# A change to a kernel

A Trainium2 kernel in raw Bass. Each change is traced through the code before it is run; then its result is given, and at the end why.

## The inputs

From the reference program:

~~~python
D_MODEL = 1024
BATCH = 1
SEQ = 256
DEPTH = 1
DEC_BATCH = 8
DEC_SEQ = 1
PAST_LEN = 2048
PAGE_SIZE = 128
HEAD_DIM = 64
D_RWKV = D_MODEL
N_HEADS = D_RWKV // HEAD_DIM
D_DECAY_LORA = 64
D_AAA_LORA = 64
D_GATE_LORA = 128
GN_EPS = 64e-5
D_CONV = D_MODEL
CONV_WIDTH = 31
LN_EPS = 1e-5
N_EXPERTS = 64
N_GROUPS = 8
TOPK_GROUPS = 4
TOP_K = 8
D_EXPERT = 256
D_SHARED = 256
ROUTED_SCALE = 2.5
MOE_BLOCK = 256
RMS_EPS = 1e-6
O_R = 0
O_K = O_R + D_RWKV
O_V = O_K + D_RWKV
O_W = O_V + D_RWKV
O_A = O_W + D_DECAY_LORA
O_G = O_A + D_AAA_LORA
C_RWKV = O_G + D_GATE_LORA
O_GLU = C_RWKV
O_MIX = O_GLU + 2 * D_CONV
C_IN = O_MIX + 2 * D_MODEL
kernel_name = 'rwkv7_conformer_conv_moe_hybrid_step'
~~~

The reference program's inputs, by name, type and shape:

~~~text
x_prompt: float32 [1, 256, 1024]
x_sample: float32 [8, 1, 1024]
state_wkv: float32 [1, 8, 16, 64, 64]
state_shift: float32 [1, 8, 1024]
state_conv: float32 [1, 8, 30, 1024]
norm1_g: float32 [1, 1024]
w_in: float32 [1, 1024, 7424]
mu_shift: float32 [1, 3328]
w0: float32 [1, 1024]
w_decay_up: float32 [1, 64, 1024]
a0: float32 [1, 1024]
a_up: float32 [1, 64, 1024]
g_up: float32 [1, 128, 1024]
k_k: float32 [1, 1024]
k_a: float32 [1, 1024]
r_k: float32 [1, 16, 64]
gn_g: float32 [1, 1024]
gn_b: float32 [1, 1024]
conv_w: float32 [1, 31, 1024]
conv_b: float32 [1, 1024]
cln_g: float32 [1, 1024]
cln_b: float32 [1, 1024]
w_out: float32 [1, 1024, 1024]
norm2_g: float32 [1, 1024]
w_router: float32 [1, 1024, 64]
e_bias: float32 [1, 64]
w_gate: float32 [1, 64, 1024, 256]
w_up: float32 [1, 64, 1024, 256]
w_down: float32 [1, 64, 256, 1024]
ws_gate: float32 [1, 1024, 256]
ws_up: float32 [1, 1024, 256]
ws_down: float32 [1, 256, 1024]
normf_g: float32 [1024]
~~~

## The kernel

This version passes the check below. Parts that the changes do not touch are left out, as marked.

~~~python
import numpy as np
from contextlib import ExitStack
import concourse.bass as bass
from concourse import mybir
F32 = mybir.dt.float32
U32 = mybir.dt.uint32
I32 = mybir.dt.int32
ALU = mybir.AluOpType
ACT = mybir.ActivationFunctionType
AX = mybir.AxisListType
D = 1024
NP = 256
NS = 8
NT = NP + NS
NCOL = NP + 2 * NS
KT = D // 128
NG = 4
CH = 64
NCH = NP // CH
NU = 2 * NCH
CW = 31
NE, FE = 64, 256
SLOTS = 64
MAXPASS = (NT + SLOTS - 1) // SLOTS
GN_EPS, LN_EPS, RMS_EPS = 64e-5, 1e-5, 1e-6
EXP_M05 = float(np.exp(-0.5))
LEVELS = (2, 4, 8, 16, 32)
C_R, C_K, C_V, C_LORA = 0, D, 2 * D, 3 * D
C_GLU_A = 3 * D + 256
C_GLU_B = C_GLU_A + D
C_MIX_A = C_GLU_A + 2 * D
C_MIX_B = C_MIX_A + D
GROUP_SECTIONS = (C_R, C_K, C_V, C_GLU_B, C_GLU_A, C_MIX_A, C_MIX_B)
NSEC = len(GROUP_SECTIONS)
NZ = 2 * NSEC
VECS = ('mu_shift', 'w0', 'a0', 'k_k', 'k_a', 'r_k', 'gn_g', 'gn_b', 'conv_b', 'cln_g', 'cln_b')
VROWS = {'mu_shift': 26}
# ... lines 38 to 41 left out
NVEC = _n
def constants():
# ... lines 44 to 60 left out
    parts['lower_group'] = np.tile((g[None, :] < g[:, None]).reshape(1, 64), (128, 1))
    parts['slot'] = np.tile(np.arange(SLOTS * MAXPASS)[None, :], (128, 1))
# ... lines 63 to 75 left out
CONST_ARRAY, CONST_OFF = constants()
NCONST = CONST_ARRAY.shape[1]
def layer_step(nc, A, out, stop=9):
    ctx = ExitStack()
    with ctx:
        def sb(name, shape, dt=F32):
            return ctx.enter_context(nc.sbuf_tensor(name, shape, dt))
        def sem(name):
            return ctx.enter_context(nc.semaphore(name))
        class Arena:
            def __init__(self, base, start, end):
                self.base, self.at, self.end = base, start, end
            def take(self, *dims):
                n = int(np.prod(dims))
                ap = self.base[:, self.at:self.at + n]
                self.at += n
                assert self.at <= self.end, (self.at, self.end)
                names = 'abcd'[:len(dims)]
                if len(dims) > 1:
                    ap = ap.rearrange(f"p ({' '.join(names)}) -> p {' '.join(names)}",
                                      **{names[i]: dims[i] for i in range(len(dims))})
                return ap
        TOTAL = 53200
# ... lines 99 to 101 left out
        K = {k: const[:, a:b] for k, (a, b) in CONST_OFF.items()}
        ident = K['ident']
        xrow = keep.take(3, D)
        grow = keep.take(D)
        VC = keep.take(NVEC)
        omu = keep.take(26)
        oka = keep.take(KT)
        CWT = keep.take(KT, CW)
        stat = keep.take(16)
        front0 = keep.at
        F = Arena(big, front0, TOTAL)
        C = F.take(KT, NCOL)
        GB = F.take(KT, NCOL)
        MA = F.take(KT, NCOL)
        after_groups0 = F.at
        xT = F.take(KT, NCOL)
        NW = 2
# ... lines 119 to 121 left out
        TW = F.take(NCOL)
        SG = F.take(NCOL)
        zs = F.take(2, NCOL + 1)
        LZ = F.take(3, 2, NCOL)
        DC = F.take(2, NCOL)
        AA = F.take(2, NCOL)
        G = F.take(2, NCOL)
        SB = F.take(2, NCOL)
        GA = F.take(2, NCOL)
        KK = F.take(2, NCOL)
        SQ = F.take(2, NCOL)
        INV = F.take(2, NCOL)
        O = F.take(2, NCOL)
        PP = F.take(2, NCH, CH + 1)
        IP = F.take(2, NCH, CH)
        UU = F.take(2, CW - 1 + NCOL)
        AR = F.take(NU, 2, CH)
        BP = F.take(NU, CH)
        KP = F.take(NU, CH)
# ... lines 141 to 150 left out
        QS = F.take(2, 6, NS)
        QR = F.take(256)
        QV = F.take(6, CH)
        SM = F.take(16, CH)
        SMT = F.take(16, CH)
        SA = F.take(16)
        OS = F.take(16)
        OR = F.take(256)
        SCR = F.take(2, 256)
        SCB = F.take(2, NS, CW)
        SCT = F.take(NS, CW)
        UR = F.take(256)
        QVV = F.take(16)
        SCR8 = F.take(NS)
        zero1 = F.take(1)
        VD = SMT.rearrange("p a b -> p (a b)").rearrange("p (u r n) -> p u r n", u=NU, r=2)
# ... lines 167 to 172 left out
        CD = P2.take(KT, NCOL)
        CS = P2.take(KT, NCOL)
        lnr = P2.take(NCOL)
        hrow_x = P2.take(3, D)
        qd = [nc.dram_tensor(f"qd{g}", (48, 256), F32).ap() for g in range(NG)]
        od = [nc.dram_tensor(f"od{g}", (128, 16), F32).ap() for g in range(NG)]
        ps = [ctx.enter_context(nc.psum_tensor(f"bank{i}", [128, 512], F32)) for i in range(8)]
        ZP, B = ps[0:2], ps[2:8]
# ... lines 181 to 190 left out
        S = {n: sem(n) for n in names}
# ... lines 192 to 195 left out
        def counted(eng):
            cnt = {}
            def note(ins, name):
                cnt[name] = cnt.get(name, 0) + 1
                ins.then_inc(S[name], 1)
            def link(ins, name):
                note(ins, name)
                eng.wait_ge(S[name], cnt[name])
            return note, link
        def wait(eng, name, k):
            if k > 0:
                eng.wait_ge(S[name], k)
        def z_kind(n):
            if n == 0:
                return 'dve'
            if n == 1:
                return 'dve'
            i = (n - 2) % NZ
            return 'act' if i in (6, 7) or i >= 10 else 'dve'
        def z_wait_free(eng, n):
            if n >= 2:
                kind = z_kind(n - 2)
                eng.wait_ge(S[f'z_free_{kind}'], sum(z_kind(m) == kind for m in range(n - 1)))
        vcol = lambda name, j: VC[:, VOFF[name] + j:VOFF[name] + j + 1]
        mucol = lambda i: VC[:, VOFF['mu_shift'] + i:VOFF['mu_shift'] + i + 1]
        w_in = A['w_in'][0].rearrange("(k p) c -> p k c", p=128)
        halves = ((0, 64), (64, 128))
        PASS = NE * SLOTS
        yrows = nc.dram_tensor("yrows", (MAXPASS * PASS, D), F32).ap()
        NSLOT = 4
        ring0 = TOTAL - NSLOT * 3 * 2048
        assert P2.at <= ring0, (P2.at, ring0)
        E = Arena(big, front0, ring0)
        x2p = E.take(3, D)
# ... lines 230 to 240 left out
        NEP = NE + 4
# ... lines 242 to 244 left out
        OH = [E.take(3, SLOTS) for _ in range(2)]
        code, code8, gate8 = E.take(3, NE), E.take(3, 8), E.take(3, 8)
        rowf, rowu = E.take(3, 8), E.take(3, 8).bitcast(U32)
        E8 = E.take(8, NE)
        xeT = [E.take(KT, SLOTS) for _ in range(2)]
        hsg = E.take(2 * SLOTS)
        hT = [E.take(2, SLOTS) for _ in range(2)]
        ye = [E.take(D) for _ in range(4)]
        slot_w = []
        for i in range(NSLOT):
            W_ = Arena(big, ring0 + i * 6144, ring0 + (i + 1) * 6144)
            slot_w.append((W_.take(KT, FE), W_.take(KT, FE), W_.take(2, D)))
        back = big[:, ring0:ring0 + 24 * D].rearrange("p (t j d) -> p t j d", t=3, j=8)
        ps_x, ps_h, ps_y = (ps[0], ps[1]), (ps[2], ps[3]), ((ps[4], ps[5]), (ps[6], ps[7]))
        for n in """wg_in wu_in wd_in""".split():
            for i in range(NSLOT):
                S[f'{n}{i}'] = sem(f'{n}{i}')
        for i in range(4):
            S[f'y_out{i}'] = sem(f'y_out{i}')
        for i in range(5):
            S[f'back_in{i}'] = sem(f'back_in{i}')
        for n in """
          gx_mm ov_out code_ready sum_ready ov_pe ov_act ov_dve sc_ready2 hsg_ready grow_in wr_in h2_ready
          h2std_ready x2_ready x2t_mm x2t_ready rt_mm sc_ready mk_ready pos_mm cnt_ready shg_mm shs_ready
          shh_ready shd_mm shy_ready oh_ready xet_ready h_mm sig_ready ht_ready yx_mm ye_act ye_dve ov_w
          fin_std fin_ready fin_out sp_own rout_ready
        """.split():
            S[n] = sem(n)
        def load_item(sp, part, slot, src):
            dst = slot_w[slot][part]
            if part < 2:
                ap = src.rearrange("(p k) f -> p k f", k=KT)
            else:
                ap = src.rearrange("(j p) d -> p j d", p=128)
            sp.dma_start(dst, ap).then_inc(S[('wg_in', 'wu_in', 'wd_in')[part] + str(slot)], 16)
        def expert_w(part, e):
            name = ('w_gate', 'w_up', 'w_down')[part]
            if isinstance(e, int):
                return A[name][0, e]
            return A[name][0, bass.ds(e, 1)].rearrange("a r c -> (a r) c")
        def moe_sp(sp):
# ... lines 286 to 292 left out
            for e in range(3):
                for part in range(3):
                    load_item(sp, part, e + 1, expert_w(part, e))
            sp.wait_ge(S['x2_ready'], 3)
            sp.dma_start(grow, A['normf_g'].rearrange("(a d) -> a d", a=1).partition_broadcast(128)) \
              .then_inc(S['grow_in'], 16)
            sp.wait_ge(S['shg_mm'], 4)
            load_item(sp, 0, 0, expert_w(0, 3))
            load_item(sp, 1, 0, expert_w(1, 3))
            sp.wait_ge(S['shy_ready'], 6)
            load_item(sp, 2, 0, expert_w(2, 3))
            with sp.Fori(1, NE // 4) as i:
# ... lines 305 to 313 left out
            for c in range(1, MAXPASS):
                with sp.If(count > SLOTS * c):
                    if c == 1:
                        sp.wait_ge(S['yx_mm'], NE)
                    with sp.Fori(0, NE) as e:
                        n = (c - 1) * NE + e
                        if c == 1:
                            with sp.If(e > 0):
                                sp.wait_ge(S['ov_pe'], 3 * n)
                                sp.sem_inc(S['sp_own'], 1)
                        else:
                            sp.wait_ge(S['ov_pe'], 3 * n)
                        for part, name in enumerate(('w_gate', 'w_up', 'w_down')):
                            ap = expert_w(part, e)
                            ap = (ap.rearrange("(p k) f -> p k f", k=KT) if part < 2
                                  else ap.rearrange("(j p) d -> p j d", p=128))
                            sp.dma_start(slot_w[0][part], ap).then_inc(S['ov_w'], 16)
            sp.wait_ge(S['fin_ready'], 3)
            sp.dma_start(out['y_p'][0].rearrange("(t p) d -> p t d", p=128), xrow[:, 0:2, :]).then_inc(S['fin_out'], 16)
            sp.dma_start(out['y_s'][:, 0, :], xrow[0:NS, 2, :]).then_inc(S['fin_out'], 16)
            sp.wait_ge(S['fin_out'], 32)
        TAIL = (0, 2, 1)
        def tile_rows(t):
            return 128 if t < 2 else NS
        def moe_pe(pe, note, mm):
# ... lines 339 to 354 left out
            sw = slot_w[0]
            for j in range(2):
                for part in range(2):
                    if j == 0:
                        pe.wait_ge(S[('wg_in0', 'wu_in0')[part]], 16)
                    for k in range(KT):
                        ins = mm(ps[2 * part + j][:, 0:NT], sw[part][:, k, 128 * j:128 * j + 128], x2T[:, k, :],
                                 k == 0, k == KT - 1)
                    note(ins, 'shg_mm')
            pe.wait_ge(S['mk_ready'], 1)
            for t in range(3):
                for s in range(t + 1):
# ... lines 367 to 373 left out
            for n, (t, h) in enumerate((t, h) for t in range(3) for h in range(2)):
# ... lines 375 to 379 left out
                note(ins, 'shd_mm')
            pe.wait_ge(S['rout_ready'], 1)
            pe.wait_ge(S['shy_ready'], 6)
            def gather_rows(bank, oh):
                for k in range(KT):
                    for t in range(3):
                        r = tile_rows(t)
                        ins = mm(bank[:, SLOTS * k:SLOTS * k + SLOTS], x2p[0:r, t, 128 * k:128 * k + 128],
                                 oh[0:r, t, :], t == 0, t == 2)
                return ins
            def collect(e, b):
                pe.wait_ge(S['oh_ready'], e + 1)
                if not (isinstance(e, int) and e < 2):
                    pe.wait_ge(S['xet_ready'], e - 1)
                note(gather_rows(ps_x[b % 2], OH[b % 2]), 'gx_mm')
            def gate_up(e, i, b):
                s = (b + 1) % 4
                turns = i + (2 if b == 3 else 1)
                pe.wait_ge(S['xet_ready'], e + 1)
                if not (isinstance(e, int) and e < 2):
                    pe.wait_ge(S['ht_ready'], e - 1)
                for part in range(2):
                    pe.wait_ge(S[('wg_in', 'wu_in')[part] + str(s)], 16 * turns)
                    for j in range(2):
                        c = SLOTS * (2 * part + j)
                        for k in range(KT):
                            ins = mm(ps_h[b % 2][:, c:c + SLOTS], slot_w[s][part][:, k, 128 * j:128 * j + 128],
                                     xeT[b % 2][:, k, :], k == 0, k == KT - 1)
                note(ins, 'h_mm')
            def down(e, i, b):
                s = (b + 1) % 4
                turns = i + (2 if b == 3 else 1)
                pe.wait_ge(S['ht_ready'], e + 1)
                pe.wait_ge(S[f'wd_in{s}'], 16 * turns)
                if not (isinstance(e, int) and e < 2):
                    pe.wait_ge(S['ye_act'], e - 1)
                    pe.wait_ge(S['ye_dve'], e - 1)
                for h in range(2):
                    for j in range(2):
                        ins = mm(ps_y[b % 2][h][0:SLOTS, :], hT[b % 2][:, j, :], slot_w[s][2][:, j, 512 * h:512 * h + 512],
                                 j == 0, j == 1)
                note(ins, 'yx_mm')
            def four(i):
                for b in range(4):
                    e = 4 * i + b
                    collect(e + 1, b + 1)
                    gate_up(e, i, b)
                    if b:
                        down(e - 1, i, b - 1)
                    elif not isinstance(i, int):
                        down(e - 1, i - 1, 3)
            collect(0, 0)
            four(0)
            with pe.Fori(1, NE // 4) as i:
                four(i)
            down(NE - 1, NE // 4 - 1, 3)
            pe.wait_ge(S['cnt_ready'], 1)
            count = pe.value_load(cnti[0:1, 0:1])
            for c in range(1, MAXPASS):
                with pe.If(count > SLOTS * c):
                    if c == 1:
                        pe.wait_ge(S['ye_act'], NE)
                        pe.wait_ge(S['ye_dve'], NE)
                    with pe.Fori(0, NE) as e:
                        n = (c - 1) * NE + e + 1
                        pe.wait_ge(S['ov_dve'], 4 * n - 3)
                        gather_rows(ps_x[0], OH[0]).then_inc(S['ov_pe'], 1)
                        pe.wait_ge(S['ov_act'], 3 * n - 2)
                        pe.wait_ge(S['ov_w'], 48 * n)
                        for part in range(2):
                            for j in range(2):
                                cc = SLOTS * (2 * part + j)
                                for k in range(KT):
                                    ins = mm(ps_h[0][:, cc:cc + SLOTS], slot_w[0][part][:, k, 128 * j:128 * j + 128],
                                             xeT[0][:, k, :], k == 0, k == KT - 1)
                        ins.then_inc(S['ov_pe'], 1)
                        pe.wait_ge(S['ov_dve'], 4 * n - 1)
                        for h in range(2):
                            for j in range(2):
                                ins = mm(ps_y[0][h][0:SLOTS, :], hT[0][:, j, :],
                                         slot_w[0][2][:, j, 512 * h:512 * h + 512], j == 0, j == 1)
                        ins.then_inc(S['ov_pe'], 1)
        def moe_act(act, note, link, fn):
            for t in range(3):
# ... lines 464 to 479 left out
            for j in range(2):
                act.wait_ge(S['shg_mm'], 2 * j + 1)
                note(fn(sgs[:, j, :], ps[j][:, 0:NT], ACT.Sigmoid), 'shs_ready')
            def turned(e, b):
                act.wait_ge(S['gx_mm'], e + 1)
                if not (isinstance(e, int) and e < 2):
                    act.wait_ge(S['h_mm'], e - 1)
                note(fn(xeT[b % 2].rearrange("p k n -> p (k n)"), ps_x[b % 2][:, 0:KT * SLOTS], ACT.Copy), 'xet_ready')
            def sigma(e, b):
                act.wait_ge(S['h_mm'], e + 1)
                if not (isinstance(e, int) and e < 1):
                    act.wait_ge(S['ht_ready'], e)
                note(fn(hsg, ps_h[b % 2][:, 0:2 * SLOTS], ACT.Sigmoid), 'sig_ready')
            def store(e, b, turns):
                act.wait_ge(S['yx_mm'], e + 1)
                if not (isinstance(turns, int) and turns < 1):
                    act.wait_ge(S[f'y_out{b % 4}'], 16 * turns)
                note(fn(ye[b % 4][0:SLOTS, 0:512], ps_y[b % 2][0][0:SLOTS, :], ACT.Copy), 'ye_act')
                act.wait_ge(S['ye_act'], e + 1)
                act.wait_ge(S['ye_dve'], e + 1)
                act.dma_start(yrows[bass.ds(e * SLOTS, SLOTS), :], ye[b % 4][0:SLOTS, :]) \
                    .then_inc(S[f'y_out{b % 4}'], 16)
            def four(i):
                for b in range(4):
                    e = 4 * i + b
                    turned(e + 1, b + 1)
                    sigma(e, b)
                    if b:
                        store(e - 1, b - 1, i)
                    elif not isinstance(i, int):
                        store(e - 1, 3, i - 1)
            turned(0, 0)
            four(0)
            with act.Fori(1, NE // 4) as i:
                four(i)
            store(NE - 1, 3, NE // 4 - 1)
            act.wait_ge(S['cnt_ready'], 1)
            count = act.value_load(cnti[0:1, 0:1])
            for c in range(1, MAXPASS):
                with act.If(count > SLOTS * c):
                    if c == 1:
                        act.wait_ge(S['y_out0'], 16 * (NE // 4))
                    with act.Fori(0, NE) as e:
                        n = (c - 1) * NE + e + 1
                        act.wait_ge(S['ov_pe'], 3 * n - 2)
                        fn(xeT[0].rearrange("p k n -> p (k n)"), ps_x[0][:, 0:KT * SLOTS], ACT.Copy) \
                            .then_inc(S['ov_act'], 1)
                        act.wait_ge(S['ov_pe'], 3 * n - 1)
                        fn(hsg, ps_h[0][:, 0:2 * SLOTS], ACT.Sigmoid).then_inc(S['ov_act'], 1)
                        act.wait_ge(S['ov_pe'], 3 * n)
                        fn(ye[0][0:SLOTS, 0:512], ps_y[0][0][0:SLOTS, :], ACT.Copy).then_inc(S['ov_act'], 1)
                        act.wait_ge(S['ov_act'], 3 * n)
                        act.wait_ge(S['ov_dve'], 4 * n)
                        act.dma_start(yrows[bass.ds(e * SLOTS + PASS * c, SLOTS), :], ye[0][0:SLOTS, :]) \
                            .then_inc(S['ov_out'], 16)
                        act.wait_ge(S['ov_out'], 16 * n)
            for n, t in enumerate(TAIL):
                r = tile_rows(t)
# ... lines 538 to 541 left out
        def moe_dve(dve, note, link, v):
            M, AD = ALU.mult, ALU.add
# ... lines 544 to 603 left out
            link(v.tensor_copy(cnti, cntf), 'cnt_ready')
            def onehot(e, b):
                if not (isinstance(e, int) and e < 2):
                    dve.wait_ge(S['gx_mm'], e - 1)
                col = posm[:, :, e:e + 1] if isinstance(e, int) else posm[:, :, bass.ds(e, 1)]
                note(v.tensor_tensor(OH[b % 2], K['slot'][:, 0:SLOTS].unsqueeze(1).broadcast_to([128, 3, SLOTS]),
                                     col.broadcast_to([128, 3, SLOTS]), ALU.is_equal), 'oh_ready')
            onehot(0, 0)
            onehot(1, 1)
            for j in range(2):
                dve.wait_ge(S['shs_ready'], j + 1)
                link(v.tensor_tensor(sgs[:, j, :], sgs[:, j, :], ps[j][:, 0:NT], M), chain)
                dve.wait_ge(S['shg_mm'], 2 * j + 2)
                note(v.tensor_tensor(hsh[:, j, :], sgs[:, j, :], ps[2 + j][:, 0:NT], M), 'shh_ready')
            for n, (t, h) in enumerate((t, h) for t in range(3) for h in range(2)):
# ... lines 619 to 621 left out
                note(v.tensor_tensor(x, x, ps[(4, 5, 6, 1, 2, 3)[n]][0:r, :], AD), 'shy_ready')
            def hidden(e, b):
                dve.wait_ge(S['sig_ready'], e + 1)
                if not (isinstance(e, int) and e < 2):
                    dve.wait_ge(S['yx_mm'], e - 1)
                note(v.tensor_tensor(hsg, hsg, ps_h[b % 2][:, 0:2 * SLOTS], M), 'hsg_ready')
                dve.wait_ge(S['hsg_ready'], e + 1)
                note(v.tensor_tensor(hT[b % 2].rearrange("p j n -> p (j n)"), hsg,
                                     ps_h[b % 2][:, 2 * SLOTS:4 * SLOTS], M), 'ht_ready')
            def take(e, b, turns):
                dve.wait_ge(S['yx_mm'], e + 1)
                if not (isinstance(turns, int) and turns < 1):
                    dve.wait_ge(S[f'y_out{b % 4}'], 16 * turns)
                note(v.tensor_copy(ye[b % 4][0:SLOTS, 512:1024], ps_y[b % 2][1][0:SLOTS, :]), 'ye_dve')
            def four(i):
                for b in range(4):
                    e = 4 * i + b
                    onehot(e + 2, b + 2)
                    hidden(e, b)
                    if b:
                        take(e - 1, b - 1, i)
                    elif not isinstance(i, int):
                        take(e - 1, 3, i - 1)
            four(0)
            for t in range(3):
                link(v.tensor_scalar(code[:, t, :], K['slot'][:, 0:NE], float(SLOTS), 1.0, M, AD), chain)
            link(v.tensor_tensor(code, code, posm[:, :, 0:NE], AD), chain)
# ... lines 649 to 657 left out
                link(v.tensor_reduce(gate8[:, t, :], E8, AX.X, AD), chain)
            link(v.tensor_scalar(rowf, code8, -1.0, None, AD), chain)
            link(v.tensor_copy(rowu, rowf), 'code_ready')
            with dve.Fori(1, NE // 4) as i:
                four(i)
            take(NE - 1, 3, NE // 4 - 1)
            count = dve.value_load(cnti[0:1, 0:1])
            for c in range(1, MAXPASS):
                with dve.If(count > SLOTS * c):
                    if c == 1:
                        dve.wait_ge(S['gx_mm'], NE + 1)
                        dve.wait_ge(S['y_out0'], 16 * (NE // 4))
                    with dve.Fori(0, NE) as e:
                        n = (c - 1) * NE + e + 1
                        v.tensor_tensor(OH[0], K['slot'][:, SLOTS * c:SLOTS * c + SLOTS].unsqueeze(1)
                                        .broadcast_to([128, 3, SLOTS]),
                                        posm[:, :, bass.ds(e, 1)].broadcast_to([128, 3, SLOTS]),
                                        ALU.is_equal).then_inc(S['ov_dve'], 1)
                        dve.wait_ge(S['ov_act'], 3 * n - 1)
                        v.tensor_tensor(hsg, hsg, ps_h[0][:, 0:2 * SLOTS], M).then_inc(S['ov_dve'], 1)
                        dve.wait_ge(S['ov_dve'], 4 * n - 2)
                        v.tensor_tensor(hT[0].rearrange("p j n -> p (j n)"), hsg, ps_h[0][:, 2 * SLOTS:4 * SLOTS], M) \
                            .then_inc(S['ov_dve'], 1)
                        dve.wait_ge(S['ov_pe'], 3 * n)
                        v.tensor_copy(ye[0][0:SLOTS, 512:1024], ps_y[0][1][0:SLOTS, :]).then_inc(S['ov_dve'], 1)
                        dve.wait_ge(S['ov_out'], 16 * n)
            dve.wait_ge(S['grow_in'], 32)
            q = 0
            def finish(n, t):
                r = tile_rows(t)
                dve.wait_ge(S['fin_std'], n + 1)
                link(v.reciprocal(stat[0:r, 6 + t:7 + t], stat[0:r, 3 + t:4 + t]), chain)
                note(v.scalar_tensor_tensor(out=xrow[0:r, t, :], in0=xrow[0:r, t, :], scalar=stat[0:r, 6 + t:7 + t],
                                            in1=grow[0:r, :], op0=M, op1=M), 'fin_ready')
# ... lines 692 to 700 left out
                    finish(n - 1, TAIL[n - 1])
            finish(2, TAIL[2])
        def moe_pool(pool):
            pool.wait_ge(S['code_ready'], 1)
            for b in range(4):
                pool.wait_ge(S[f'y_out{b}'], 16 * (NE // 4))
            pool.wait_ge(S['cnt_ready'], 1)
            count = pool.value_load(cnti[0:1, 0:1])
            for c in range(MAXPASS):
                with pool.If(count > SLOTS * c):
                    with pool.If(count < SLOTS * (c + 1) + 1):
                        if c:
                            pool.wait_ge(S['ov_out'], 16 * NE * c)
                        q = -1
                        for t in TAIL:
                            r = tile_rows(t)
                            for j in range(8):
                                if j == 0 or (j == 4 and t < 2):
                                    q += 1
                                pool.indirect_dma_start(
                                    out=back[0:r, t, j, :], out_offset=None, in_=yrows[0:PASS * (c + 1), :],
                                    in_offset=bass.IndirectOffsetOnAxis(ap=rowu[0:r, t, j:j + 1], axis=0)) \
                                    .then_inc(S[f'back_in{q}'], 16)
# ... lines 724 to 764 left out
            def mm(out_, lhsT, rhs, start=True, stop=True):
                return nc.tensor.matmul(out_, lhsT=lhsT, rhs=rhs, start=start, stop=stop)
# ... lines 767 to 788 left out
            def z_tile(n):
                q = n // 2
                if n % 2 == 0:
                    pe.wait_ge(win_in[q % NW], 16 * (q // NW + 1))
                z_wait_free(pe, n)
                for k in range(KT):
                    ins = mm(ZP[n % 2][:, 0:NCOL], wring[q % NW][:, k, 128 * (n % 2):128 * (n % 2) + 128],
                             xT[:, k, :], k == 0, k == KT - 1)
                note(ins, 'zt_mm')
# ... lines 798 to 805 left out
                def ring_bank():
                    i = ring[0]
                    ring[0] += 1
                    wait(pe, 'tr_free', i - 2)
                    return B[(1, 4, 5)[i % 3]]
# ... lines 811 to 847 left out
                def tr_units(src, h):
                    bank = ring_bank()
                    for u in range(4 * h, 4 * h + 4):
                        ins = nc.tensor.transpose(bank[:, 128 * (u % 4):128 * (u % 4) + 128], src[:, u, :], ident)
                    note(ins, 'tr_mm')
                def tr_v(p):
                    bank = ring_bank()
                    for c in range(NCH):
                        ins = nc.tensor.transpose(
                            bank[:, 128 * c:128 * c + 128],
                            VD[:, NCH * p + c, :, :].rearrange("p r n -> p (r n)"), ident)
                    note(ins, 'tr_mm')
                def tr_samples():
                    bank = ring_bank()
                    for p in range(2):
                        ins = nc.tensor.transpose(bank[0:48, 128 * p:128 * p + 128],
                                                  QS[:, p, :, :].rearrange("p q s -> p (q s)"), ident)
                    note(ins, 'tr_mm')
                def tr_conv_state():
                    pe.wait_ge(scr_in, 16 * (g + 1))
                    bank = ring_bank()
                    for p in range(2):
                        for h in range(2):
                            ins = nc.tensor.transpose(bank[:, 240 * p + 120 * h:240 * p + 120 * h + 120],
                                                      SCR[0:120, h, 128 * p:128 * p + 128], ident[0:120, 0:120])
                    note(ins, 'tr_mm')
                def tr_new_conv():
                    bank = ring_bank()
                    for p in range(2):
                        ins = nc.tensor.transpose(bank[0:46, 128 * p:128 * p + 128], UU[:, p, 256:302], ident)
                    note(ins, 'tr_mm')
# ... lines 879 to 986 left out
            def fn(out_, in_, f, **kw):
                return nc.scalar.activation(out_, in_, f, **kw)
# ... lines 989 to 1012 left out
            def shift_part(n, i):
                act.wait_ge(S['zt_mm'], n + 1)
                note(fn(zs[:, n % 2, 1:NCOL + 1], ZP[n % 2][:, 0:NCOL], ACT.Copy, scale=mucol(i)), 'zs_ready')
# ... lines 1016 to 1025 left out
                def from_ring():
                    i = ring[0]
                    ring[0] += 1
                    act.wait_ge(S['tr_mm'], i + 1)
                    return B[(1, 4, 5)[i % 3]]
# ... lines 1031 to 1050 left out
                def gate_tile(i):
                    act.wait_ge(S['zt_mm'], z0 + i + 1)
                    dst = GA[:, i - 10, :] if i < 12 else GB[:, 2 * g + i - 12, :]
                    note(fn(dst, ZP[(z0 + i) % 2][:, 0:NCOL], ACT.Sigmoid), 'z_free_act')
                def copy_units(dst, h):
                    b = from_ring()
                    note(fn(dst[:, 4 * h:4 * h + 4, :].rearrange("p u n -> p (u n)"), b[:, :], ACT.Copy), 'tr_free')
                def copy_v(p):
                    b = from_ring()
                    bu = b[:, :].rearrange("p (u n) -> p u n", u=NCH)
                    for lo, hi in halves:
                        nc.scalar.activation(V_bd[lo:hi, NCH * p:NCH * p + NCH, lo:hi], bu[lo:hi, :, lo:hi], ACT.Copy)
                    fn(V_st[0:64, NCH * p:NCH * p + NCH, :], bu[0:64, :, 0:64], ACT.Copy)
                    note(fn(V_st[64:128, NCH * p:NCH * p + NCH, :], bu[64:128, :, 64:128], ACT.Copy), 'tr_free')
                def copy_samples():
                    b = from_ring()
                    wait(act, 'qv_sent', 16 * g)
                    note(fn(QR[0:48, :], b[0:48, 0:256], ACT.Copy), 'tr_free')
                def copy_conv_state():
                    b = from_ring()
                    for p in range(2):
                        ins = fn(SCB[:, p, :, 0:CW - 1],
                                 b[:, 240 * p:240 * p + 240].rearrange("p (s w) -> p s w", s=NS), ACT.Copy)
                    note(ins, 'tr_free')
                def copy_new_conv():
                    b = from_ring()
                    wait(act, 'conv_out', 32 * g)
                    note(fn(UR[0:46, :], b[0:46, 0:256], ACT.Copy), 'tr_free')
# ... lines 1079 to 1122 left out
        def _(dve):
            note, link = counted(dve)
            v = nc.vector
            M, AD, SU = ALU.mult, ALU.add, ALU.subtract
# ... lines 1127 to 1143 left out
            def shifted(n, i, dst):
                dve.wait_ge(S['zs_ready'], (n if n < 2 else 2 + 6 * ((n - 2) // NZ) + (n - 2) % NZ) + 1)
                note(v.scalar_tensor_tensor(out=dst, in0=ZP[n % 2][:, 0:NCOL], scalar=omu[:, i:i + 1],
                                            in1=zs[:, n % 2, 0:NCOL], op0=M, op1=AD), 'z_free_dve')
# ... lines 1148 to 1150 left out
            for g in range(NG):
# ... lines 1152 to 1159 left out
                R_, K_, V_ = LZ[:, 0], LZ[:, 1], LZ[:, 2]
# ... lines 1161 to 1223 left out
                def taps():
                    for w in range(CW):
                        for p in range(2):
                            acc, u = C[:, 2 * g + p, 0:NP], UU[:, p, w:w + NP]
                            cw = CWT[:, 2 * g + p, w:w + 1]
                            if w:
                                dve.wait_ge(S['tap'], 62 * g + 2 * w + p - 1)
                            if w == 0:
                                note(v.tensor_scalar(acc, u, cw, col('conv_b', p), M, AD), 'tap')
                            else:
                                note(v.scalar_tensor_tensor(out=acc, in0=u, scalar=cw, in1=acc, op0=M, op1=AD), 'tap')
                            yield
                tap = taps()
                def some_taps(n):
                    for _ in range(n):
                        next(tap, None)
# ... lines 1240 to 1424 left out
_INS = ['x_prompt', 'x_sample', 'state_wkv', 'state_shift', 'state_conv', 'norm1_g', 'w_in', 'mu_shift', 'w0',
# ... lines 1426 to 1428 left out
_OUTS = [('y_p', (1, NP, D)), ('y_s', (NS, 1, D)), ('wkv_p', (1, 1, 16, CH, CH)), ('shift_p', (1, 1, D)),
         ('conv_p', (1, 1, CW - 1, D)), ('wkv_s', (1, NS, 16, CH, CH)), ('shift_s', (1, NS, D)),
         ('conv_s', (1, NS, CW - 1, D))]
def kernel(**inputs):
    import concourse.bacc as _bacc
    from concourse.bass_utils import run_bass_kernel_spmd as _run
    nc = _bacc.Bacc("TRN2", target_bir_lowering=False, num_devices=1)
    arrays = {f"in_{n}": np.ascontiguousarray(inputs[n]) for n in _INS}
    arrays["in_const"] = CONST_ARRAY
    A = {n[3:]: nc.dram_tensor(n, a.shape, F32, kind="ExternalInput").ap() for n, a in arrays.items()}
    out = {n: nc.dram_tensor(f"out_{n}", shape, F32, kind="ExternalOutput").ap() for n, shape in _OUTS}
    layer_step(nc, A, out)
    r = _run(nc, [arrays], core_ids=[0])
    return tuple(r.results[0][f"out_{n}"] for n, _ in _OUTS)
~~~

## The check

Each version is built for the chip and then run in the instruction-level simulator with its race detector on. The run must end, and the outputs must be finite and agree with the reference within bounds. A version can fail by a data race, a semaphore race, a deadlock, NaN or inf, wrong values, a read of memory that it has not written, or a refusal by the build. The simulator fills memory that was never written with NaN and refuses most reads of bytes that still belong to an earlier tile.

## Change 1, to the kernel above

~~~diff
--- before.py
+++ after.py
@@ -202,6 +202,8 @@
                 note(ins, name)
                 eng.wait_ge(S[name], cnt[name])
             return note, link
+        def settle(eng):
+            eng.sem_inc(S['passed'], 1)
         def wait(eng, name, k):
             if k > 0:
                 eng.wait_ge(S[name], k)
@@ -221,6 +223,7 @@
         w_in = A['w_in'][0].rearrange("(k p) c -> p k c", p=128)
         halves = ((0, 64), (64, 128))
         PASS = NE * SLOTS
+        xg = nc.dram_tensor("xg", (NT, D), F32).ap()
         yrows = nc.dram_tensor("yrows", (MAXPASS * PASS, D), F32).ap()
         NSLOT = 4
         ring0 = TOTAL - NSLOT * 3 * 2048
@@ -248,6 +251,8 @@
         E8 = E.take(8, NE)
         xeT = [E.take(KT, SLOTS) for _ in range(2)]
         hsg = E.take(2 * SLOTS)
+        idxu = E.take(4).bitcast(U32)
+        xe = [E.take(D) for _ in range(4)]
         hT = [E.take(2, SLOTS) for _ in range(2)]
         ye = [E.take(D) for _ in range(4)]
         slot_w = []
@@ -255,19 +260,20 @@
             W_ = Arena(big, ring0 + i * 6144, ring0 + (i + 1) * 6144)
             slot_w.append((W_.take(KT, FE), W_.take(KT, FE), W_.take(2, D)))
         back = big[:, ring0:ring0 + 24 * D].rearrange("p (t j d) -> p t j d", t=3, j=8)
-        ps_x, ps_h, ps_y = (ps[0], ps[1]), (ps[2], ps[3]), ((ps[4], ps[5]), (ps[6], ps[7]))
-        for n in """wg_in wu_in wd_in""".split():
+        ps_idx, ps_x, ps_h, ps_y = ps[0], ps[1], (ps[2], ps[3]), ((ps[4], ps[5]), (ps[6], ps[7]))
+        for n in """wgu_in wd_in""".split():
             for i in range(NSLOT):
                 S[f'{n}{i}'] = sem(f'{n}{i}')
         for i in range(4):
+            S[f'gath{i}'] = sem(f'gath{i}')
             S[f'y_out{i}'] = sem(f'y_out{i}')
         for i in range(5):
             S[f'back_in{i}'] = sem(f'back_in{i}')
         for n in """
-          gx_mm ov_out code_ready sum_ready ov_pe ov_act ov_dve sc_ready2 hsg_ready grow_in wr_in h2_ready
-          h2std_ready x2_ready x2t_mm x2t_ready rt_mm sc_ready mk_ready pos_mm cnt_ready shg_mm shs_ready
-          shh_ready shd_mm shy_ready oh_ready xet_ready h_mm sig_ready ht_ready yx_mm ye_act ye_dve ov_w
-          fin_std fin_ready fin_out sp_own rout_ready
+          idx_mm idx_ready xtr_mm x2_out ov_gath passed ov_out code_ready sum_ready ov_pe ov_act ov_dve
+          sc_ready2 hsg_ready grow_in wr_in h2_ready h2std_ready x2_ready x2t_mm x2t_ready rt_mm sc_ready
+          mk_ready pos_mm cnt_ready shg_mm shs_ready shh_ready shd_mm shy_ready oh_ready xet_ready h_mm
+          sig_ready ht_ready yx_mm ye_act ye_dve ov_w fin_std fin_ready fin_out rout_ready
         """.split():
             S[n] = sem(n)
         def load_item(sp, part, slot, src):
@@ -276,7 +282,7 @@
                 ap = src.rearrange("(p k) f -> p k f", k=KT)
             else:
                 ap = src.rearrange("(j p) d -> p j d", p=128)
-            sp.dma_start(dst, ap).then_inc(S[('wg_in', 'wu_in', 'wd_in')[part] + str(slot)], 16)
+            sp.dma_start(dst, ap).then_inc(S[('wgu_in', 'wgu_in', 'wd_in')[part] + str(slot)], 16)
         def expert_w(part, e):
             name = ('w_gate', 'w_up', 'w_down')[part]
             if isinstance(e, int):
@@ -296,6 +302,8 @@
             sp.wait_ge(S['x2_ready'], 3)
             sp.dma_start(grow, A['normf_g'].rearrange("(a d) -> a d", a=1).partition_broadcast(128)) \
               .then_inc(S['grow_in'], 16)
+            sp.dma_start(xg[0:NP, :].rearrange("(t p) d -> p t d", p=128), x2p[:, 0:2, :]).then_inc(S['x2_out'], 16)
+            sp.dma_start(xg[NP:NT, :], x2p[0:NS, 2, :]).then_inc(S['x2_out'], 16)
             sp.wait_ge(S['shg_mm'], 4)
             load_item(sp, 0, 0, expert_w(0, 3))
             load_item(sp, 1, 0, expert_w(1, 3))
@@ -319,10 +327,10 @@
                         n = (c - 1) * NE + e
                         if c == 1:
                             with sp.If(e > 0):
-                                sp.wait_ge(S['ov_pe'], 3 * n)
-                                sp.sem_inc(S['sp_own'], 1)
+                                sp.wait_ge(S['ov_pe'], 4 * n)
+                                settle(sp)
                         else:
-                            sp.wait_ge(S['ov_pe'], 3 * n)
+                            sp.wait_ge(S['ov_pe'], 4 * n)
                         for part, name in enumerate(('w_gate', 'w_up', 'w_down')):
                             ap = expert_w(part, e)
                             ap = (ap.rearrange("(p k) f -> p k f", k=KT) if part < 2
@@ -355,8 +363,8 @@
             sw = slot_w[0]
             for j in range(2):
                 for part in range(2):
-                    if j == 0:
-                        pe.wait_ge(S[('wg_in0', 'wu_in0')[part]], 16)
+                    if j == 0 and part == 0:
+                        pe.wait_ge(S['wgu_in0'], 32)
                     for k in range(KT):
                         ins = mm(ps[2 * part + j][:, 0:NT], sw[part][:, k, 128 * j:128 * j + 128], x2T[:, k, :],
                                  k == 0, k == KT - 1)
@@ -380,26 +388,35 @@
                 note(ins, 'shd_mm')
             pe.wait_ge(S['rout_ready'], 1)
             pe.wait_ge(S['shy_ready'], 6)
-            def gather_rows(bank, oh):
+            def lists(col, oh):
+                for t in range(3):
+                    r = tile_rows(t)
+                    ins = mm(ps_idx[0:SLOTS, col:col + 1], oh[0:r, t, :], K['token'][0:r, t:t + 1], t == 0, t == 2)
+                return ins
+            def rows_over(x):
                 for k in range(KT):
-                    for t in range(3):
-                        r = tile_rows(t)
-                        ins = mm(bank[:, SLOTS * k:SLOTS * k + SLOTS], x2p[0:r, t, 128 * k:128 * k + 128],
-                                 oh[0:r, t, :], t == 0, t == 2)
+                    ins = nc.tensor.transpose(ps_x[:, SLOTS * k:SLOTS * k + SLOTS],
+                                              x[0:SLOTS, 128 * k:128 * k + 128], ident[0:SLOTS, 0:SLOTS])
                 return ins
-            def collect(e, b):
+            def index(e, b):
                 pe.wait_ge(S['oh_ready'], e + 1)
-                if not (isinstance(e, int) and e < 2):
-                    pe.wait_ge(S['xet_ready'], e - 1)
-                note(gather_rows(ps_x[b % 2], OH[b % 2]), 'gx_mm')
+                if not (isinstance(e, int) and e < 1):
+                    pe.wait_ge(S['idx_ready'], e)
+                note(lists(b % 4, OH[b % 2]), 'idx_mm')
+            def turn(e, b, turns):
+                pe.wait_ge(S[f'gath{b % 4}'], 16 * (turns + 1))
+                if not (isinstance(e, int) and e < 1):
+                    pe.wait_ge(S['xet_ready'], e)
+                settle(pe)
+                note(rows_over(xe[b % 4]), 'xtr_mm')
             def gate_up(e, i, b):
                 s = (b + 1) % 4
                 turns = i + (2 if b == 3 else 1)
                 pe.wait_ge(S['xet_ready'], e + 1)
                 if not (isinstance(e, int) and e < 2):
                     pe.wait_ge(S['ht_ready'], e - 1)
+                pe.wait_ge(S[f'wgu_in{s}'], 32 * turns)
                 for part in range(2):
-                    pe.wait_ge(S[('wg_in', 'wu_in')[part] + str(s)], 16 * turns)
                     for j in range(2):
                         c = SLOTS * (2 * part + j)
                         for k in range(KT):
@@ -422,13 +439,16 @@
             def four(i):
                 for b in range(4):
                     e = 4 * i + b
-                    collect(e + 1, b + 1)
+                    index(e + 3, b + 3)
+                    turn(e + 1, b + 1, i if b < 3 else i + 1)
                     gate_up(e, i, b)
                     if b:
                         down(e - 1, i, b - 1)
                     elif not isinstance(i, int):
                         down(e - 1, i - 1, 3)
-            collect(0, 0)
+            for e in range(3):
+                index(e, e)
+            turn(0, 0, 0)
             four(0)
             with pe.Fori(1, NE // 4) as i:
                 four(i)
@@ -442,8 +462,11 @@
                         pe.wait_ge(S['ye_dve'], NE)
                     with pe.Fori(0, NE) as e:
                         n = (c - 1) * NE + e + 1
-                        pe.wait_ge(S['ov_dve'], 4 * n - 3)
-                        gather_rows(ps_x[0], OH[0]).then_inc(S['ov_pe'], 1)
+                        pe.wait_ge(S['ov_dve'], 5 * n - 4)
+                        lists(0, OH[0]).then_inc(S['ov_pe'], 1)
+                        pe.wait_ge(S['ov_gath'], 16 * n)
+                        settle(pe)
+                        rows_over(xe[0]).then_inc(S['ov_pe'], 1)
                         pe.wait_ge(S['ov_act'], 3 * n - 2)
                         pe.wait_ge(S['ov_w'], 48 * n)
                         for part in range(2):
@@ -453,7 +476,7 @@
                                     ins = mm(ps_h[0][:, cc:cc + SLOTS], slot_w[0][part][:, k, 128 * j:128 * j + 128],
                                              xeT[0][:, k, :], k == 0, k == KT - 1)
                         ins.then_inc(S['ov_pe'], 1)
-                        pe.wait_ge(S['ov_dve'], 4 * n - 1)
+                        pe.wait_ge(S['ov_dve'], 5 * n - 1)
                         for h in range(2):
                             for j in range(2):
                                 ins = mm(ps_y[0][h][0:SLOTS, :], hT[0][:, j, :],
@@ -481,10 +504,10 @@
                 act.wait_ge(S['shg_mm'], 2 * j + 1)
                 note(fn(sgs[:, j, :], ps[j][:, 0:NT], ACT.Sigmoid), 'shs_ready')
             def turned(e, b):
-                act.wait_ge(S['gx_mm'], e + 1)
+                act.wait_ge(S['xtr_mm'], e + 1)
                 if not (isinstance(e, int) and e < 2):
                     act.wait_ge(S['h_mm'], e - 1)
-                note(fn(xeT[b % 2].rearrange("p k n -> p (k n)"), ps_x[b % 2][:, 0:KT * SLOTS], ACT.Copy), 'xet_ready')
+                note(fn(xeT[b % 2].rearrange("p k n -> p (k n)"), ps_x[:, 0:KT * SLOTS], ACT.Copy), 'xet_ready')
             def sigma(e, b):
                 act.wait_ge(S['h_mm'], e + 1)
                 if not (isinstance(e, int) and e < 1):
@@ -506,11 +529,12 @@
                     sigma(e, b)
                     if b:
                         store(e - 1, b - 1, i)
-                    elif not isinstance(i, int):
+                    elif not (isinstance(i, int) and i < 1):
                         store(e - 1, 3, i - 1)
             turned(0, 0)
             four(0)
-            with act.Fori(1, NE // 4) as i:
+            four(1)
+            with act.Fori(2, NE // 4) as i:
                 four(i)
             store(NE - 1, 3, NE // 4 - 1)
             act.wait_ge(S['cnt_ready'], 1)
@@ -521,15 +545,15 @@
                         act.wait_ge(S['y_out0'], 16 * (NE // 4))
                     with act.Fori(0, NE) as e:
                         n = (c - 1) * NE + e + 1
-                        act.wait_ge(S['ov_pe'], 3 * n - 2)
-                        fn(xeT[0].rearrange("p k n -> p (k n)"), ps_x[0][:, 0:KT * SLOTS], ACT.Copy) \
+                        act.wait_ge(S['ov_pe'], 4 * n - 2)
+                        fn(xeT[0].rearrange("p k n -> p (k n)"), ps_x[:, 0:KT * SLOTS], ACT.Copy) \
                             .then_inc(S['ov_act'], 1)
-                        act.wait_ge(S['ov_pe'], 3 * n - 1)
+                        act.wait_ge(S['ov_pe'], 4 * n - 1)
                         fn(hsg, ps_h[0][:, 0:2 * SLOTS], ACT.Sigmoid).then_inc(S['ov_act'], 1)
-                        act.wait_ge(S['ov_pe'], 3 * n)
+                        act.wait_ge(S['ov_pe'], 4 * n)
                         fn(ye[0][0:SLOTS, 0:512], ps_y[0][0][0:SLOTS, :], ACT.Copy).then_inc(S['ov_act'], 1)
                         act.wait_ge(S['ov_act'], 3 * n)
-                        act.wait_ge(S['ov_dve'], 4 * n)
+                        act.wait_ge(S['ov_dve'], 5 * n)
                         act.dma_start(yrows[bass.ds(e * SLOTS + PASS * c, SLOTS), :], ye[0][0:SLOTS, :]) \
                             .then_inc(S['ov_out'], 16)
                         act.wait_ge(S['ov_out'], 16 * n)
@@ -604,10 +628,15 @@
             link(v.tensor_copy(cnti, cntf), 'cnt_ready')
             def onehot(e, b):
                 if not (isinstance(e, int) and e < 2):
-                    dve.wait_ge(S['gx_mm'], e - 1)
+                    dve.wait_ge(S['idx_mm'], e - 1)
                 col = posm[:, :, e:e + 1] if isinstance(e, int) else posm[:, :, bass.ds(e, 1)]
                 note(v.tensor_tensor(OH[b % 2], K['slot'][:, 0:SLOTS].unsqueeze(1).broadcast_to([128, 3, SLOTS]),
                                      col.broadcast_to([128, 3, SLOTS]), ALU.is_equal), 'oh_ready')
+            def fetch_rows(e, b):
+                dve.wait_ge(S['idx_mm'], e + 1)
+                if not (isinstance(e, int) and e < 4):
+                    dve.wait_ge(S['xtr_mm'], e - 3)
+                note(v.tensor_copy(idxu[0:SLOTS, b % 4:b % 4 + 1], ps_idx[0:SLOTS, b % 4:b % 4 + 1]), 'idx_ready')
             onehot(0, 0)
             onehot(1, 1)
             for j in range(2):
@@ -636,12 +665,17 @@
             def four(i):
                 for b in range(4):
                     e = 4 * i + b
-                    onehot(e + 2, b + 2)
+                    fetch_rows(e + 3, b + 3)
+                    onehot(e + 4, b + 4)
                     hidden(e, b)
                     if b:
                         take(e - 1, b - 1, i)
-                    elif not isinstance(i, int):
+                    elif not (isinstance(i, int) and i < 1):
                         take(e - 1, 3, i - 1)
+            for e in range(2):
+                fetch_rows(e, e)
+                onehot(e + 2, e + 2)
+            fetch_rows(2, 2)
             four(0)
             for t in range(3):
                 link(v.tensor_scalar(code[:, t, :], K['slot'][:, 0:NE], float(SLOTS), 1.0, M, AD), chain)
@@ -658,14 +692,16 @@
                 link(v.tensor_reduce(gate8[:, t, :], E8, AX.X, AD), chain)
             link(v.tensor_scalar(rowf, code8, -1.0, None, AD), chain)
             link(v.tensor_copy(rowu, rowf), 'code_ready')
-            with dve.Fori(1, NE // 4) as i:
+            four(1)
+            with dve.Fori(2, NE // 4) as i:
                 four(i)
             take(NE - 1, 3, NE // 4 - 1)
             count = dve.value_load(cnti[0:1, 0:1])
             for c in range(1, MAXPASS):
                 with dve.If(count > SLOTS * c):
                     if c == 1:
-                        dve.wait_ge(S['gx_mm'], NE + 1)
+                        dve.wait_ge(S['idx_mm'], NE + 3)
+                        dve.wait_ge(S['gath0'], 16 * (NE // 4 + 1))
                         dve.wait_ge(S['y_out0'], 16 * (NE // 4))
                     with dve.Fori(0, NE) as e:
                         n = (c - 1) * NE + e + 1
@@ -673,12 +709,14 @@
                                         .broadcast_to([128, 3, SLOTS]),
                                         posm[:, :, bass.ds(e, 1)].broadcast_to([128, 3, SLOTS]),
                                         ALU.is_equal).then_inc(S['ov_dve'], 1)
+                        dve.wait_ge(S['ov_pe'], 4 * n - 3)
+                        v.tensor_copy(idxu[0:SLOTS, 0:1], ps_idx[0:SLOTS, 0:1]).then_inc(S['ov_dve'], 1)
                         dve.wait_ge(S['ov_act'], 3 * n - 1)
                         v.tensor_tensor(hsg, hsg, ps_h[0][:, 0:2 * SLOTS], M).then_inc(S['ov_dve'], 1)
-                        dve.wait_ge(S['ov_dve'], 4 * n - 2)
+                        dve.wait_ge(S['ov_dve'], 5 * n - 2)
                         v.tensor_tensor(hT[0].rearrange("p j n -> p (j n)"), hsg, ps_h[0][:, 2 * SLOTS:4 * SLOTS], M) \
                             .then_inc(S['ov_dve'], 1)
-                        dve.wait_ge(S['ov_pe'], 3 * n)
+                        dve.wait_ge(S['ov_pe'], 4 * n)
                         v.tensor_copy(ye[0][0:SLOTS, 512:1024], ps_y[0][1][0:SLOTS, :]).then_inc(S['ov_dve'], 1)
                         dve.wait_ge(S['ov_out'], 16 * n)
             dve.wait_ge(S['grow_in'], 32)
@@ -701,11 +739,36 @@
                     finish(n - 1, TAIL[n - 1])
             finish(2, TAIL[2])
         def moe_pool(pool):
+            def fetch(x, col, sem_name):
+                pool.indirect_dma_start(out=x[0:SLOTS, :], out_offset=None, in_=xg,
+                                        in_offset=bass.IndirectOffsetOnAxis(ap=idxu[0:SLOTS, col:col + 1], axis=0)) \
+                    .then_inc(S[sem_name], 16)
+            def gather(e, b):
+                pool.wait_ge(S['idx_ready'], e + 1)
+                if not (isinstance(e, int) and e < 4):
+                    pool.wait_ge(S['xtr_mm'], e - 3)
+                settle(pool)
+                fetch(xe[b % 4], b % 4, f'gath{b % 4}')
+            pool.wait_ge(S['x2_out'], 32)
+            for e in range(6):
+                gather(e, e)
+            with pool.Fori(1, NE // 4) as i:
+                for b in range(4):
+                    gather(4 * i + b + 2, b + 2)
+            gather(NE + 2, NE + 2)
             pool.wait_ge(S['code_ready'], 1)
             for b in range(4):
                 pool.wait_ge(S[f'y_out{b}'], 16 * (NE // 4))
             pool.wait_ge(S['cnt_ready'], 1)
             count = pool.value_load(cnti[0:1, 0:1])
+            with pool.If(count > SLOTS):
+                for c in range(1, MAXPASS):
+                    with pool.If(count > SLOTS * c):
+                        with pool.Fori(0, NE) as e:
+                            n = (c - 1) * NE + e + 1
+                            pool.wait_ge(S['ov_dve'], 5 * n - 3)
+                            settle(pool)
+                            fetch(xe[0], 0, 'ov_gath')
             for c in range(MAXPASS):
                 with pool.If(count > SLOTS * c):
                     with pool.If(count < SLOTS * (c + 1) + 1):
~~~

### Trace

1. Hunks in order.
- `settle(eng)`: a sequencer `sem_inc` on the new semaphore `passed`, which no printed line waits on.
- New DRAM tensor `xg` (264, 1024).
- Arena E gains `idxu` (4 words, U32) and `xe[0..3]` (4 × 1024 words).
- PSUM: `ps_idx`=bank 0, `ps_x`=bank 1 (single); `wg_in`/`wu_in` merge into `wgu_in`; new `gath0..3`, `idx_mm`, `idx_ready`, `xtr_mm`, `x2_out`, `ov_gath`, `passed`; `gx_mm`, `sp_own` go.
- `load_item`: parts 0 and 1 both increment `wgu_in{slot}`.
- SP: two DMAs `x2p` → `xg`; overflow waits become `4 * n`.
- PE: `wgu_in0 >= 32`; `lists`, `rows_over`, `index`, `turn` replace `gather_rows`, `collect`; reads `K['token']`; the overflow loop has 4 increments.
- ACT: `turned` waits on `xtr_mm`; `four(1)` peeled.
- DVE: `fetch_rows` copies bank 0 to `idxu`; `onehot` runs four ahead; `four(1)` peeled; the overflow loop has 5 increments.
- Pool: `gather` does an indirect DMA `xg` → `xe`; an overflow gather loop.

2. Does `K['token']` exist? `K` is built from `CONST_OFF`, and no hunk touches `constants()`. The printed keys are `lower_group`, `slot`, `ident`; the rest are left out, so this is open.

3. Does arena E fit? `ring0` = 53200 − 24576 = 28624 words. The addition is 4100 words, 16400 bytes per partition. `front0` rests on `NCONST`, whose parts are left out, as are lines 230 to 240 and 242 to 244, so the total cannot be formed. The printed E items without the addition come to about 9900 words.

4. Semaphore count: −4 (`wg`/`wu` merged), +4 (`gath`), +6 names, −2 names; net +4. The base list `names` is left out.

5. `posm` index: PE runs `index` for e = 0..66 (last `four`, e=63: `index(66)`), DVE runs `onehot` for 0..67. `NEP = NE + 4` = 68 would hold column 67, but the allocation and writer of `posm` are left out. `oh_ready` ends at 68; PE needs 67.

6. Who writes `xg` before the first read? SP waits `x2_ready >= 3`, then writes rows 0..255 and 256..263; `pool.wait_ge(S['x2_out'], 32)` is the full count of both. An empty slot has an all-zero one-hot column, so its index is 0, a written row, provided `token` holds row numbers 0..263. The F32 → U32 `tensor_copy` from PSUM to SBUF is on DVE, exact below 2^24.

7. `wgu_in`: two DMAs share it and only multiples of 32 are awaited. `gate_up` b=3, i=0 uses slot 0 with turns 2: 64 = shared load (32) plus expert 3 (32), the latter issued after `shg_mm >= 4`, hence after the wait for 32. The refill loop (lines 305 to 313) is left out.

8. Bank 0. `index(e)` waits `idx_ready >= e`, so `fetch_rows(e-1)` has left the bank; `fetch_rows(e)` waits `idx_mm >= e+1`. PE and DVE alternate strictly. `index(0)` follows `shy_ready >= 6`, a DVE increment later than the DVE reads of `ps[0]`, `ps[1]`, which follow `shs_ready`. `OH[e%2]`: `onehot(e)` waits `idx_mm >= e-1`, which is `index(e-2)`, its last reader.

9. Bank 1 and `xe`. `turn(e)` for e = 0..64 waits `xet_ready >= e`, the copy out of bank 1 by `turned(e-1)`. `gath` counts: `turn(1)` needs `gath1 >= 16`; `turn(4)` (i=0, b=3) `gath0 >= 32`; `turn(64)` turns 16, `gath0 >= 272`: gathers 0, 4, …, 64 are 17 × 16. Pool order: 0..5, loop i=1 gives 6..9, i=15 gives 62..65, then 66 on slot 2; slots `(b+2)%4` match e%4. `gather(e)` waits `xtr_mm >= e-3`, `turn(e-4)`, the last reader of that `xe`. `idxu[e%4]` is rewritten after the same `xtr_mm` count, and `turn(e-4)` waited for gather e−4 to complete. The transposes are [64,128] → [128,64] fp32, 512 columns in one bank. All closed by these waits.

10. Deadlock? PE at trip e: `index(e+3)` needs `onehot(e+3)` and `fetch_rows(e+2)`, both from DVE trip e−1. DVE `fetch_rows(e+3)` needs `index(e+3)` and `xtr_mm >= e`, earlier on PE. `hidden(e-1)` needs `gate_up(e-1)`, issued in PE trip e−1. Prologue: `index(2)` needs `onehot(2)`, after `fetch_rows(0)`; `index(1)` needs `fetch_rows(0)`, but DVE first does the `shy_ready` work, which PE has already fed. `gather(66)` needs `idx_ready >= 67` (67 fetches) and `xtr_mm >= 63` (ends at 65). No cycle. The peeled `four(1)` issues `store(3, 3, 0)` and `take(3, 3, 0)` with an integer 0 and skips the zero wait.

11. Gathers 65 and 66: who waits for them? `gath1` ends at 272 (1, 5, …, 65), PE waits at most 256 (`turn(61)`); `gath2` ends at 272, PE waits 256. So no wait on `gath1` or `gath2` reaches these two DMAs. They write `xe[1]`, `xe[2]` and read `idxu` columns 1, 2; the overflow loop touches only `xe[0]` and column 0, and `back` lies above `ring0`. No printed access conflicts. How the simulator treats DMAs without such a wait at the end, the Trainium skill does not say.

12. Gather semaphores. The Trainium skill, "DMA: Bandwidth & Descriptors", warns that two DMAs in flight on one semaphore can meet a wait early. Gather e+4 on the same `gath` is issued after `xtr_mm >= e+1`, after PE's wait on gather e, and `settle(pe)` stands behind that wait. One in flight per semaphore. `passed` gets increments from SP, PE and Pool with no wait on it.

13. Overflow loop, taken only if `count > 64`. PE increments per trip: `lists` 4n−3, `rows_over` 4n−2, gate/up 4n−1, down 4n. DVE: one-hot 5n−4, index copy 5n−3, `hsg` 5n−2, `hT` 5n−1, `ye` 5n. n=1: PE waits `ov_dve` 1, DVE `ov_pe` 1, Pool `ov_dve` 2, PE `ov_gath` 16, ACT `ov_pe` 2, 3, 4, PE `ov_dve` 4, ACT `ov_dve` 5. All match. Entry: `idx_mm >= 67` covers `OH[0]` (`index(66)`), `gath0 >= 272` covers `idxu` column 0. Does Pool's first write of `xe[0]` follow `turn(64)`? It follows `y_out3 >= 256`, after `down(63)`, after `turn(64)` on PE, where matmuls complete in order (the Trainium skill, "PSUM — Partial Sum Buffer"). First `lists` against `fetch_rows(66)`: `ye_dve >= 64` comes later on the DVE queue, the same kind of increment as `ov_dve >= 1`.

14. Weighing. Every printed count agrees and no printed access is left unordered. The riskiest new access is the gather into `xe[b % 4]`, closed by `xtr_mm >= e - 3` and `gath` at `16 * (turns + 1)`. Open: `K['token']`, arena space and semaphore total (build refusal), `posm` column 67, gathers 65 and 66. On the printed lines the forecast is a pass.

Verdict before the run: it passes the check (chance of passing: 62 in 100).

### Result

The version passed the check.

## Why change 1 passed

A near version failed with a data race:

~~~text
PsumBankConflict: PSUM bank conflict (core 0): DVE READ(bank0) and the earlier PE WRITE(bank0) both use PSUM bank 0, partitions 0-31, and nothing orders them: the earlier instruction is PE instruction #1675 and engine DVE is only synchronized with PE instructions through #1673.
Prior Instruction I-2459 :  PE Matmult out=[dt.float32@bank0_set+1:[[512, 64], [1, 1]]] in=[dt.float32@big_set+1538:[[53200, 128], [1, 1]], dt.float32@big_set+15154:[[53200, 128], [1, 64]]] start_tensor_calc=False stop_tensor_calc=False tile_size=(128, 64) tile_position=(0, 0) 
[cut]
~~~

From that version to this one:

~~~diff
--- before.py
+++ after.py
@@ -401,6 +401,6 @@
             def index(e, b):
                 pe.wait_ge(S['oh_ready'], e + 1)
-                if not (isinstance(e, int) and e < 4):
-                    pe.wait_ge(S['idx_ready'], e - 3)
+                if not (isinstance(e, int) and e < 1):
+                    pe.wait_ge(S['idx_ready'], e)
                 note(lists(b % 4, OH[b % 2]), 'idx_mm')
             def turn(e, b, turns):
@@ -530,9 +530,10 @@
                     if b:
                         store(e - 1, b - 1, i)
-                    elif not isinstance(i, int):
+                    elif not (isinstance(i, int) and i < 1):
                         store(e - 1, 3, i - 1)
             turned(0, 0)
             four(0)
-            with act.Fori(1, NE // 4) as i:
+            four(1)
+            with act.Fori(2, NE // 4) as i:
                 four(i)
             store(NE - 1, 3, NE // 4 - 1)
@@ -670,5 +671,5 @@
                     if b:
                         take(e - 1, b - 1, i)
-                    elif not isinstance(i, int):
+                    elif not (isinstance(i, int) and i < 1):
                         take(e - 1, 3, i - 1)
             for e in range(2):
@@ -692,5 +693,6 @@
             link(v.tensor_scalar(rowf, code8, -1.0, None, AD), chain)
             link(v.tensor_copy(rowu, rowf), 'code_ready')
-            with dve.Fori(1, NE // 4) as i:
+            four(1)
+            with dve.Fori(2, NE // 4) as i:
                 four(i)
             take(NE - 1, 3, NE // 4 - 1)
~~~

The four index columns `ps_idx[0:SLOTS, col:col + 1]` all lie in bank 0, partitions 0 to 63. The Trainium skill, "PSUM — Partial Sum Buffer", gives the rule: two engines on one bank and quadrant collide even at different columns. The message applies the same rule.

The line that holds is `pe.wait_ge(S['idx_ready'], e)` in `index`: PE writes the list of expert e only after `fetch_rows(e-1)` has completed. `fetch_rows(e)` waits `idx_mm >= e + 1`, so PE and DVE alternate on the bank.

The near version waited `idx_ready >= e - 3`, and not at all for e < 4. That guards the reuse of a column, not the bank. I-2459 writes `bank0_set+1` on 64 partitions with start and stop both false: the middle matmul (t = 1) of a `lists` call on column 1, likely `index(1)`. The DVE read is likely `fetch_rows(0)`, whose wait `idx_mm >= 1` covers `index(0)` alone; this fits DVE being synchronized through #1673 while the write is #1675. With the present line, `index(1)` needs `idx_ready >= 1`, which that copy increments.

The kernel before the change alternated banks with `ps_x[b % 2]`, so a wait two trips back was enough. The chip: not run.

The trace in hindsight. Step 8 decided it: it quoted the `idx_ready >= e` wait and showed strict alternation on bank 0. Step 14 ranked the gather into `xe` as riskiest, whereas the near version broke at bank 0.

Step 3 is false in one number: "about 9900 words"; the printed items add up to 9760.

Steps 2 to 5 and 7 rested partly on left-out lines and said so. The pass settles that `K['token']` exists, that arena and semaphores fit, that column 67 of `posm` is readable, and that in this kernel gathers 65 and 66 need no wait on their last `gath` counts. No run shows whether `count > 64` held, so step 13 is not confirmed.

To carry over. When a change packs several rotating results into columns of one PSUM bank, check that the PE write for trip e waits for the other engine's read of trip e−1. A wait sized to the column rotation leaves the bank shared.
